# A change to a kernel

A Trainium2 kernel in Tile. Each change is traced through the code before it is run; then its result is given, and at the end why.

## The inputs

From the reference program:

~~~python
D_MODEL = 1024
BATCH = 1
SEQ = 1024
DEPTH = 1
CHUNK = 64
MEM_LEN = 256
CONV_DIM = D_MODEL
CONV_WIDTH = 3
SB_HEADS = 16
SB_HEAD_DIM = 64
SB_DIM = SB_HEADS * SB_HEAD_DIM
SB_BLOCK = 128
X_HEADS = 4
X_HEAD_DIM = 256
X_DIM = X_HEADS * X_HEAD_DIM
N_BRANCH = 3
D_FF = 4 * D_MODEL
EPS = 1e-6
IN_SPLITS = [CONV_DIM, CONV_DIM, CONV_DIM, SB_DIM, SB_DIM, SB_DIM, X_DIM, N_BRANCH * D_MODEL]
IN_COLS = int(sum(IN_SPLITS))
kernel_name = "hybrid_conv_stickbreaking_memxattn_block"
_drawn_inputs = setup_inputs
def setup_inputs(seed: int = 0) -> dict:
    key = jax.random.key(seed)
    ks = jax.random.split(key, 20)
    f32 = jnp.float32
    def nrm(k, shape, fan_in):
        return jax.random.normal(k, shape, f32) * (fan_in ** -0.5)
    def gain(k, shape):
        return 1.0 + 0.02 * jax.random.normal(k, shape, f32)
    L = DEPTH
    return {
        "x": jax.random.normal(ks[0], (BATCH, SEQ, D_MODEL), f32),
        "mem": jax.random.normal(ks[1], (BATCH, MEM_LEN, D_MODEL), f32),
        "g_mix": gain(ks[2], (L, D_MODEL)),
        "g_mem": gain(ks[3], (L, D_MODEL)),
        "w_in": nrm(ks[4], (L, D_MODEL, IN_COLS), D_MODEL),
        "conv_w": nrm(ks[5], (L, CONV_WIDTH, CONV_DIM), CONV_WIDTH),
        "w_conv_out": nrm(ks[6], (L, CONV_DIM, D_MODEL), CONV_DIM),
        "w_sb_out": nrm(ks[7], (L, SB_DIM, D_MODEL), SB_DIM),
        "q_norm_g": gain(ks[8], (L, X_HEAD_DIM)),
        "k_norm_g": gain(ks[9], (L, X_HEAD_DIM)),
        "w_mem_kv": nrm(ks[10], (L, D_MODEL, 2 * X_DIM), D_MODEL),
        "w_x_out": nrm(ks[11], (L, X_DIM, D_MODEL), X_DIM),
        "w_out": nrm(ks[12], (L, D_MODEL, D_MODEL), D_MODEL),
        "g_mlp": gain(ks[13], (L, D_MODEL)),
        "w_up": nrm(ks[14], (L, D_MODEL, D_FF), D_MODEL),
        "w_down": nrm(ks[15], (L, D_FF, D_MODEL), D_FF),
    }
def setup_inputs(seed=0):
    import zlib
    import numpy as np
    out = dict(_drawn_inputs(seed))
    spreads = {}
    factors = {'g_mix': 2.896, 'g_mem': 8.0, 'q_norm_g': 8.0, 'k_norm_g': 8.0, 'g_mlp': 12.154}
    for name, (base, spread) in spreads.items():
        noise = np.random.default_rng([zlib.crc32(name.encode()), seed]).standard_normal(out[name].shape)
        drawn = base * np.exp(spread * noise) if base else spread * noise
        out[name] = __import__('jax').numpy.asarray(drawn.astype(out[name].dtype))
    for name, factor in factors.items():
        out[name] = (out[name] * factor).astype(out[name].dtype)
    return out
~~~

## The kernel

This version passes the check below. Parts that the changes do not touch are left out, as marked.

~~~python
from contextlib import ExitStack
import numpy as np
import concourse.bass as bass
import concourse.tile as tile
from concourse import mybir
from concourse.masks import make_identity
from concourse._compat import with_exitstack
F32 = mybir.dt.float32
F32R = mybir.dt.float32r
AF = mybir.ActivationFunctionType
ALU = mybir.AluOpType
AX = mybir.AxisListType
P = 128
T = 1024
D = 1024
M = 256
KT = D // P
NPAIR = 8
NXH = 4
NM = M // P
FF = 4096
NQ = 4
EPS = 1e-6
C_CONV, C_GMIX, C_GMEM, C_GMLP, C_GQ, C_GK, C_N = 0, 24, 32, 40, 48, 50, 52
CT_H, CT_B, CT_C, CT_Q, CT_K, CT_XQ, CT_G = 0, 8, 16, 24, 32, 48, 56
N_PAGES = 40
def f32v(ap):
    return ap.bitcast(F32)
@with_exitstack
def block_kernel(ctx, tc, x, mem, small, w_in, w_v, w_kv, w_co, w_so, w_xo, w_out, w_up, w_dn, out):
    nc = tc.nc
    const = ctx.enter_context(tc.tile_pool(name="const", bufs=1))
    rawp = ctx.enter_context(tc.tile_pool(name="rawp", bufs=4))
    whlp = ctx.enter_context(tc.tile_pool(name="whlp", bufs=3))
    pgp = ctx.enter_context(tc.tile_pool(name="pgp", bufs=N_PAGES))
    stp = ctx.enter_context(tc.tile_pool(name="stp", bufs=8))
    hpp = ctx.enter_context(tc.tile_pool(name="hpp", bufs=3))
    ps_d = ctx.enter_context(tc.tile_pool(name="ps_d", bufs=3, space=bass.MemoryType.PSUM))
    ps_z = ctx.enter_context(tc.tile_pool(name="ps_z", bufs=2, space=bass.MemoryType.PSUM))
    ps_t = ctx.enter_context(tc.tile_pool(name="ps_t", bufs=2, space=bass.MemoryType.PSUM))
    ps_o = ctx.enter_context(tc.tile_pool(name="ps_o", bufs=1, space=bass.MemoryType.PSUM))
    dram = ctx.enter_context(tc.tile_pool(name="dram", bufs=1, space=bass.MemoryType.DRAM))
    uid = [0]
    def nm(s):
        uid[0] += 1
        return f"{s}_{uid[0]}"
    def page(dt=F32R, shape=(P, 1024)):
        return pgp.tile(list(shape), dt, tag="pg", name=nm("pg"))
    def stat(n):
        return stp.tile([P, n], F32, tag=f"st{n}", name=nm("st"))
    def pd():
        return ps_d.tile([P, 512], F32, tag="d", name=nm("d"))
    def pz():
        return ps_z.tile([P, 512], F32, tag="z", name=nm("z"))
    def pt():
        return ps_t.tile([P, 512], F32, tag="t", name=nm("t"))
    def po():
        return ps_o.tile([P, 512], F32, tag="o", name=nm("o"))
    def load(src):
        raw = rawp.tile([P, 1024], F32, tag="raw", name=nm("raw"))
        nc.sync.dma_start(out=raw, in_=src)
        return raw
    pin = [True]
    def split_w(raw, hl):
        a = nc.scalar.copy(hl[0], raw)
        b = nc.vector.tensor_tensor(out=hl[1], in0=raw, in1=f32v(hl[0]), op=ALU.subtract)
        if pin[0]:
            tc.keep_in_program_order(a)
            tc.keep_in_program_order(b)
    def halves(raw, paged=False):
        if paged:
            hl = (page(), page())
        else:
            w = whlp.tile([P, 2, 1024], F32R, tag="whl", name=nm("whl"))
            hl = (w[:, 0, :], w[:, 1, :])
        split_w(raw, hl)
        return hl
    def unit(src, paged=False):
        return halves(load(src), paged)
    def split(src, hi, lo, scale=None):
        if scale is None:
            nc.scalar.copy(hi, src)
            nc.vector.tensor_tensor(out=lo, in0=src, in1=f32v(hi), op=ALU.subtract)
        else:
            nc.scalar.activation(hi, src, AF.Copy, scale=scale)
            nc.vector.scalar_tensor_tensor(
                out=lo, in0=src, scalar=scale, in1=f32v(hi), op0=ALU.mult, op1=ALU.subtract
            )
    def mm3(ps, pairs):
        n = len(pairs)
        for i, ((ah, al), (bh, bl)) in enumerate(pairs):
            nc.tensor.matmul(ps, lhsT=ah, rhs=bh, start=i == 0, stop=False)
            nc.tensor.matmul(ps, lhsT=ah, rhs=bl, start=False, stop=False)
            nc.tensor.matmul(ps, lhsT=al, rhs=bh, start=False, stop=i == n - 1)
    def cut(hl, a, b):
        return (hl[0][:, a:b], hl[1][:, a:b])
    ident = const.tile([P, P], F32, name="ident")
    make_identity(nc, ident)
    sm = const.tile([P, C_N], F32, name="sm")
    nc.sync.dma_start(out=sm, in_=small)
    mhalf = const.tile([P, 8], F32, name="mhalf")
    nc.vector.memset(mhalf, -0.5)
    ones = const.tile([P, 1], F32, name="ones")
    nc.vector.memset(ones, 1.0)
    zero = const.tile([P, 1], F32, name="zero")
    nc.vector.memset(zero, 0.0)
    def rstd(ss, n, dim):
        a = stat(n)
        nc.vector.tensor_scalar(
            out=a, in0=ss, scalar1=1.0 / dim, scalar2=EPS, op0=ALU.mult, op1=ALU.add
        )
        r = stat(n)
        nc.gpsimd.tensor_tensor(out=r, in0=a, in1=mhalf[:, 0:n], op=ALU.pow)
        return r
    def normed(src):
        ss = stat(1)
        xn = page(F32)
        nc.scalar.activation(xn, src, AF.Square, accum_out=ss)
        r = rstd(ss, 1, D)
        nc.vector.tensor_scalar_mul(xn, src, r)
        return xn
    def load_rows(src, r0, n):
        tiles = []
        for i in range(n):
            t = page(F32)
            nc.sync.dma_start(out=t, in_=src[r0 + i * P : r0 + (i + 1) * P, :])
            tiles.append(t)
        return tiles
    def norm_transpose(rows, dst, gcol):
        n = len(rows) * P
        for k in range(KT):
            tp = pt()
            for i, r in enumerate(rows):
                nc.tensor.transpose(tp[:, i * P : (i + 1) * P], r[:, k * P : (k + 1) * P], ident)
            hi, lo = dst(k)
            split(tp[:, 0:n], hi, lo, scale=sm[:, gcol + k : gcol + k + 1])
            yield
    def run(gen):
        for _ in gen:
            pass
    def chain(*gens):
        for g in gens:
            yield from g
    def fill(gen, n):
        for _ in range(n):
            next(gen, None)
    def weave(a, b, n=1):
        for _ in a:
            fill(b, n)
        run(b)
    def mm3_steps(ps, pairs, cuts=2):
        n = len(pairs)
        for i, ((ah, al), (bh, bl)) in enumerate(pairs):
            nc.tensor.matmul(ps, lhsT=ah, rhs=bh, start=i == 0, stop=False)
            nc.tensor.matmul(ps, lhsT=ah, rhs=bl, start=False, stop=False)
            nc.tensor.matmul(ps, lhsT=al, rhs=bh, start=False, stop=i == n - 1)
            if (i + 1) % (n // cuts) == 0:
                yield
    def project_steps(w, th, done, cuts=2):
        ps = pd()
        yield from mm3_steps(
            ps, [(cut(w, k * P, (k + 1) * P), hx(k, th)) for k in range(KT)], cuts
        )
        done(ps)
    def project(w, th):
        got = []
        for _ in project_steps(w, th, got.append):
            pass
        return got[0]
    order = tc.keep_in_program_order
    def vec(out, a, op, b):
        order(nc.vector.tensor_tensor(out=out, in0=a, in1=b, op=op))
    def act(out, in_, f=AF.Copy, **kw):
        order(nc.scalar.activation(out, in_, f, **kw))
    def flat(t):
        return t.rearrange("p a b -> p (a b)")
    def pair(dt=F32):
        return page(dt, (P, 2, 512))
    def split_o(src, hi, lo):
        act(hi, src)
        vec(lo, src, ALU.subtract, f32v(hi))
    def split_pair(t):
        hi, lo = pair(F32R), pair(F32R)
        split_o(flat(t), flat(hi), flat(lo))
        return [(hi[:, j, :], lo[:, j, :]) for j in range(2)]
    def whl_pair(src):
        w = whlp.tile([P, 2, 1024], F32R, tag="whl", name=nm("whl"))
        split_o(src, w[:, 0, :], w[:, 1, :])
        return [cut((w[:, 0, :], w[:, 1, :]), j * 512, j * 512 + 512) for j in range(2)]
    def chain_mm(ps, a, b, first=False, last=False):
        n = len(a)
        for i, ((ah, al), (bh, bl)) in enumerate(zip(a, b)):
            go = dict(skip_group_check=not first)
            m_ = nc.tensor.matmul(ps, lhsT=ah, rhs=bh, start=first and i == 0, stop=False, **go)
            if i == 0:
                order(m_)
            nc.tensor.matmul(ps, lhsT=ah, rhs=bl, start=False, stop=False, **go)
            nc.tensor.matmul(ps, lhsT=al, rhs=bh, start=False, stop=i == n - 1, **go)
    class Seconds:
        def __init__(self, gcol, keep=None):
            self.gcol, self.keep = gcol, keep
            self.h = {n: [None] * 4 for n in ("11", "21", "12", "22", "t1", "t2", "t3", "t4")}
            self.raw, self.new, self.p22 = [None] * 4, [None] * 4, None
        def tile(self, rows, k, dst):
            tp = pt()
            for i, r in enumerate(rows):
                nc.tensor.transpose(tp[:, i * P : (i + 1) * P], r[:, k * P : (k + 1) * P], ident)
            nc.scalar.activation(dst, tp, AF.Copy, scale=sm[:, self.gcol + k : self.gcol + k + 1])
        def first(self, rows):
            for kk in range(4):
                raw = self.raw[kk] = pair()
                for j in range(2):
                    self.tile(rows, kk + 4 * j, raw[:, j, :])
                    yield
                hi, lo = pair(F32R), pair(F32R)
                split(flat(raw), flat(hi), flat(lo))
                self.h["11"][kk], self.h["21"][kk] = ((hi[:, j, :], lo[:, j, :]) for j in range(2))
        def second_a(self, rows, kk):
            r0, r1, ta = self.raw[kk], pair(), pair()
            for j in range(2):
                self.tile(rows, kk + 4 * j, r1[:, j, :])
            if self.keep:
                nc.gpsimd.dma_start(out=self.keep[kk // 2][:, kk % 2, :], in_=r1[:, 0, :])
            vec(ta[:, 0, :], r1[:, 0, :], ALU.subtract, r0[:, 0, :])
            vec(ta[:, 1, :], r1[:, 1, :], ALU.subtract, ta[:, 0, :])
            self.h["t1"][kk], self.h["t2"][kk] = split_pair(ta)
            vec(r0[:, 0, :], r1[:, 1, :], ALU.subtract, r1[:, 0, :])
            vec(r0[:, 1, :], r0[:, 1, :], ALU.subtract, ta[:, 1, :])
            self.new[kk] = r1
        def second_b(self, kk):
            self.h["t3"][kk], self.h["t4"][kk] = split_pair(self.raw[kk])
            if kk % 2 == 0:
                self.p22 = pair(F32R), pair(F32R)
            j = kk % 2
            self.h["22"][kk] = tuple(t_[:, j, :] for t_ in self.p22)
            split_o(self.new[kk][:, 1, :], *self.h["22"][kk])
    def col4(w):
        return [cut(w, kk * P, kk * P + P) for kk in range(4)]
    class Unit:
        def __init__(self, s1, s2, sec):
            self.s1_, self.s2_, self.h = s1, s2, sec.h
        def load(self):
            self.r1 = load(self.s1_)
            self.r2 = load(self.s2_)
        def w1(self):
            self.a11, self.a12 = whl_pair(self.r1)
        def w2(self):
            self.sa = pair()
            a21, a22 = self.r2[:, 0:512], self.r2[:, 512:1024]
            vec(self.sa[:, 1, :], a21, ALU.add, a22)
            vec(self.sa[:, 0, :], self.sa[:, 1, :], ALU.subtract, self.r1[:, 0:512])
            self.s2, self.s1 = whl_pair(flat(self.sa))
        def w3(self):
            sb = pair()
            vec(sb[:, 0, :], self.r1[:, 0:512], ALU.subtract, self.r2[:, 0:512])
            vec(sb[:, 1, :], self.r1[:, 512:1024], ALU.subtract, self.sa[:, 0, :])
            self.s3, self.s4 = whl_pair(flat(sb))
        def w4(self):
            w = pair(F32R)
            self.a22 = (w[:, 0, :], w[:, 1, :])
            split_o(self.r2[:, 512:1024], *self.a22)
        def half(self):
            return hpp.tile([P, 512], F32, tag="hp", name=nm("xh"))
        def p1(self):
            self.a, self.x0 = pd(), self.half()
            chain_mm(self.a, col4(self.a11), self.h["11"], first=True)
            act(self.x0, self.a)
        def p2(self):
            c = pz()
            chain_mm(c, col4(self.a12), self.h["21"], first=True, last=True)
            vec(self.dst(0, 0), c, ALU.add, self.x0)
            self.post(0, 0)
        def p6(self):
            chain_mm(self.a, col4(self.s2), self.h["t2"])
            self.xu = pair()
            act(self.xu[:, 0, :], self.a)
        def p5(self):
            self.c = pz()
            chain_mm(self.c, col4(self.s1), self.h["t1"], first=True)
            act(self.xu[:, 1, :], self.c)
        def p7(self):
            chain_mm(self.a, col4(self.s3), self.h["t3"])
            vec(self.dst(1, 1), self.a, ALU.add, self.xu[:, 1, :])
            self.post(1, 1)
        def p3(self):
            chain_mm(self.c, col4(self.s4), self.h["22"], last=True)
            vec(self.dst(0, 1), self.c, ALU.add, self.xu[:, 0, :])
            self.post(0, 1)
        def p4(self):
            chain_mm(self.a, col4(self.a22), self.h["t4"], last=True)
            self.direct(self.a)
        tiles = None
        def dst(self, i, j):
            if self.tiles is None:
                self.tiles = [None, None]
            if self.tiles[i] is None:
                self.tiles[i] = pair()
            return self.tiles[i][:, j, :]
        def post(self, i, j):
            pass
        def direct(self, a):
            act(self.dst(1, 0), a)
        def fin(self):
            pass
    def drive(U, extra):
        extra = iter(extra)
        def ex():
            next(extra, lambda: None)()
        NU = len(U)
        U[0].load()
        U[1].load()
        U[0].w1()
        U[1].w1()
        for u in range(2):
            ex()
            U[u].p1()
            ex()
            U[u].p2()
            U[u].w2()
        for u in range(2):
            ex()
            U[u].p6()
            ex()
            U[u].p5()
        for u in range(NU):
            un = U[u]
            nx = U[u + 1] if u + 1 < NU else None
            if u == 0:
                un.w3()
            if u < 2:
                un.w4()
            else:
                un.p1()
                U[u - 1].fin()
                un.w3()
                un.p2()
                un.w4()
            if u + 2 < NU:
                U[u + 2].load()
            if u >= 2:
                un.p6()
                un.p5()
            if u >= 1 and nx:
                nx.w1()
            un.p7()
            if u == 0:
                nx.w3()
            elif nx:
                nx.w2()
            un.p3()
            un.p4()
            if u == 0:
                un.fin()
        U[NU - 1].fin()
    q_scr = [[dram.tile([P, 1024], F32, name=f"qscr_{h}_{d2}") for d2 in range(2)] for h in range(NXH)]
    u_scr = [dram.tile([P, 1024], F32, name=f"uscr_{c}") for c in range(KT)]
    kv_scr = [[dram.tile([P, 1024], F32, name=f"kvscr_{n}_{i}") for i in range(NM)] for n in range(2)]
    h12_scr = [dram.tile([P, 2, 512], F32, name=f"h12scr_{i}") for i in range(2)]
    sec_h = Seconds(C_GMIX, h12_scr)
    def hx(k, th):
        return sec_h.h[("11", "12", "21", "22")[2 * (k // 4) + th]][k % 4]
    kv_w = {}
    def kv_load(cg):
        kv_w[cg] = [load(w_kv[cg, kp]) for kp in range(2)]
    def kv_split(cg):
        kv_w[cg] = [halves(r, kp == 1) for kp, r in enumerate(kv_w[cg])]
    def kv(cg):
        us = kv_w.pop(cg)
        to = kn if cg < 4 else vr
        for i in range(NM):
            ps = pd()[:, 0:256]
            yield from mm3_steps(
                ps,
                [
                    (cut(mem_t[k], i * P, (i + 1) * P), cut(us[k // 4], (k % 4) * 256, (k % 4) * 256 + 256))
                    for k in range(KT)
                ],
                4,
            )
            c0 = (cg % 4) * 256
            nc.scalar.copy(to[i][:, c0 : c0 + 256], ps)
    def k_norm(i):
        ss = stat(4)
        junk = page(F32)
        for h in range(NXH):
            nc.scalar.activation(
                junk[:, h * 256 : h * 256 + 256],
                kn[i][:, h * 256 : h * 256 + 256],
                AF.Square,
                accum_out=ss[:, h : h + 1],
            )
        r = rstd(ss, 4, 256)
        for h in range(NXH):
            nc.vector.tensor_scalar_mul(
                kn[i][:, h * 256 : h * 256 + 256], kn[i][:, h * 256 : h * 256 + 256], r[:, h : h + 1]
            )
        nc.gpsimd.dma_start(out=kv_scr[0][i], in_=kn[i])
    mrows = load_rows(mem, 0, NM)
    kv_load(0)
    kv_load(1)
    xrows = load_rows(x, 0, 4)
    mts = [normed(t) for t in mrows]
    mnt = [(page(), page()) for _ in range(2)]
    mem_t = [cut(mnt[k // 4], (k % 4) * M, (k % 4 + 1) * M) for k in range(KT)]
    kv_split(0)
    run(norm_transpose(mts, lambda k: mem_t[k], C_GMEM))
    kv_split(1)
    kv_load(2)
    kn = [page(F32) for _ in range(NM)]
    run(kv(0))
    rows0 = [normed(t) for t in xrows]
    kv_load(3)
    run(kv(1))
    xrows = load_rows(x, 512, 4)
    kv_split(2)
    weave(sec_h.first(rows0), kv(2))
    kv_split(3)
    kv_load(4)
    rows1 = [normed(t) for t in xrows]
    run(kv(3))
    kv_load(5)
    for i in range(NM):
        k_norm(i)
    del kn
    vr = [page(F32) for _ in range(NM)]
    for kk in range(4):
        kv_split(4 + kk)
        steps = kv(4 + kk)
        fill(steps, 4)
        if kk + 6 < 8:
            kv_load(kk + 6)
        sec_h.second_a(rows1, kk)
        run(steps)
    for i in range(NM):
        nc.gpsimd.dma_start(out=kv_scr[1][i], in_=vr[i])
    pin[0] = False
    class QUnit(Unit):
        def __init__(self, h):
            super().__init__(w_in[CT_XQ + 2 * h], w_in[CT_XQ + 2 * h + 1], sec_h)
            self.to = q_scr[h]
        def fin(self):
            for i in range(2):
                nc.gpsimd.dma_start(out=self.to[i], in_=flat(self.tiles[i]))
    def tap(c, j):
        return sm[:, C_CONV + 3 * c + j : C_CONV + 3 * c + j + 1]
    def taps(c, prod, cv, act, stt):
        act(cv, prod, AF.Copy, scale=tap(c, 2))
        for j in (1, 2):
            stt(
                out=cv[:, j:1024],
                in0=prod[:, 0 : 1024 - j],
                scalar=tap(c, 2 - j),
                in1=cv[:, j:1024],
                op0=ALU.mult,
                op1=ALU.add,
            )
    class HUnit(Unit):
        def __init__(self, c):
            super().__init__(w_in[CT_H + c], w_in[CT_H + c + 1], sec_h)
    class CUnit(Unit):
        def __init__(self, c, hu):
            super().__init__(w_in[CT_C + c], w_in[CT_C + c + 1], sec_h)
            self.c0, self.hu = c, hu
        def fin(self):
            self.cv = []
            for i in range(2):
                prod = flat(self.tiles[i])
                vec(prod, prod, ALU.mult, flat(self.hu.tiles[i]))
                cv = flat(self.hu.tiles[i])
                taps(self.c0 + i, prod, cv, act, lambda **kw: order(nc.vector.scalar_tensor_tensor(**kw)))
                self.cv.append(cv)
            self.tiles = self.hu.tiles = None
    class BUnit(Unit):
        def __init__(self, c, cu):
            super().__init__(w_in[CT_B + c], w_in[CT_B + c + 1], sec_h)
            self.c0, self.cu = c, cu
        def fin(self):
            for i in range(2):
                b = flat(self.tiles[i])
                vec(b, b, ALU.mult, self.cu.cv[i])
                nc.gpsimd.dma_start(out=u_scr[self.c0 + i], in_=b)
            self.cu.cv = self.tiles = None
    units = [QUnit(h) for h in range(NXH)]
    for c in range(2, KT, 2):
        hu = HUnit(c)
        cu = CUnit(c, hu)
        units += [hu, cu, BUnit(c, cu)]
    drive(units, [lambda kk=kk: sec_h.second_b(kk) for kk in range(4)])
    h12 = [load(t.rearrange("p a b -> p (a b)")) for t in h12_scr]
    kn = [page(F32) for _ in range(NM)]
    for i in range(NM):
        nc.sync.dma_start(out=kn[i], in_=kv_scr[0][i])
    for kk in range(4):
        if kk % 2 == 0:
            p12 = pair(F32R), pair(F32R)
        j = kk % 2
        sec_h.h["12"][kk] = tuple(t_[:, j, :] for t_ in p12)
        split_o(h12[kk // 2][:, j * 512 : j * 512 + 512], *sec_h.h["12"][kk])
    o_scr = [
        [dram.tile([P, 1024], F32, name=f"oscr_{b}_{k}") for k in range(KT)] for b in range(2)
    ]
    g_scr = [
        [dram.tile([P, 1024], F32, name=f"gscr_{b}_{k}") for k in range(KT)] for b in range(3)
    ]
    v_scr = [dram.tile([P, 4, 1024], F32, name=f"vscr_{c}") for c in range(2)]
    kx_t = [(page(), page()) for _ in range(2)]
    def kx(h, d2):
        dt_ = 2 * h + d2
        return cut(kx_t[dt_ // 4], (dt_ % 4) * M, (dt_ % 4 + 1) * M)
    def k_transpose():
        for dp in range(4):
            tp = pt()
            for d2 in range(2):
                for i in range(NM):
                    nc.tensor.transpose(
                        tp[:, d2 * M + i * P : d2 * M + (i + 1) * P],
# ... lines 517 to 520 left out
            for d2 in range(2):
                hi, lo = kx(dp, d2)
                split(tp[:, d2 * M : d2 * M + M], hi, lo, scale=sm[:, C_GK + d2 : C_GK + d2 + 1])
            yield
    def xq_load(h):
        return {"raw": [load(q_scr[h][d2]) for d2 in range(2)]}
    def xq_split(st):
        st["q"] = [(page(), page()) for _ in range(2)]
        sq = [page(F32) for _ in range(2)]
        for d2 in range(2):
            raw = st["raw"][d2]
            nc.scalar.activation(sq[d2], raw, AF.Square)
            split(raw, *st["q"][d2], scale=sm[:, C_GQ + d2 : C_GQ + d2 + 1])
        nc.gpsimd.tensor_tensor(out=sq[0], in0=sq[0], in1=sq[1], op=ALU.add)
        st["sq"] = sq[0]
    def xq_scale(st):
        sq = st["sq"]
        pss = pt()
        for t in range(8):
            nc.tensor.matmul(
                pss[:, t : t + 1], lhsT=sq[:, t * P : (t + 1) * P], rhs=ones, start=True, stop=True
            )
        r = rstd(pss[:, 0:8], 8, 256)
        st["sc"], st["nsc"] = stat(8), stat(8)
        nc.vector.tensor_scalar_mul(st["sc"], r, 1.0 / 16.0)
        nc.vector.tensor_scalar_mul(st["nsc"], r, -1.0 / 16.0)
    def x_scores(h, st, th):
        q, sc, nsc = st["q"], st["sc"], st["nsc"]
        p = page(F32, (P, 4, M))
        for tp2 in range(2):
            ps = pz()
            for t2 in range(2):
                t = 4 * th + 2 * tp2 + t2
# ... lines 554 to 577 left out
    def x_transpose(p):
        pT = (page(), page())
        for i in range(NM):
            tp = pt()
            for t4 in range(4):
                nc.tensor.transpose(tp[:, t4 * P : (t4 + 1) * P], p[:, t4, i * P : (i + 1) * P], ident)
            split(tp, pT[0][:, i * 512 : i * 512 + 512], pT[1][:, i * 512 : i * 512 + 512])
        return pT
    def x_values(h, th, pT):
        for d2 in range(2):
            ps = pd()
            c0 = h * 256 + d2 * P
            mm3(ps, [(cut(vx[i], c0, c0 + P), cut(pT, i * 512, i * 512 + 512)) for i in range(NM)])
            ob = hpp.tile([P, 512], F32, tag="hp", name=nm("ox"))
            nc.scalar.copy(ob, ps)
            nc.gpsimd.dma_start(out=o_scr[1][2 * h + d2][:, th * 512 : th * 512 + 512], in_=ob)
    def v_steps():
        us = [unit(w_v[0, kp], True) for kp in range(4)]
        for cg in range(2):
            un = []
            for j in range(8):
                if cg == 0 and j >= 4:
                    un.append(unit(w_v[1, j - 4], True))
                ps = pd()
                yield from mm3_steps(
                    ps,
# ... lines 604 to 611 left out
                vv = hpp.tile([P, 512], F32, tag="hp", name=nm("vv"))
                nc.scalar.copy(vv, ps)
                nc.gpsimd.dma_start(
                    out=v_scr[cg][:, :, j * P : (j + 1) * P], in_=vv.rearrange("p (a e) -> p a e", a=4)
                )
            us = un
    A, B = slice(0, 64), slice(64, 128)
    def sb_qk(p, st):
        ka, kb, la, lb = page(), page(), page(), page()
        w = unit(w_in[CT_K + p])
        for th in range(2):
            s = slice(th * 512, th * 512 + 512)
            def done(ps):
                nc.scalar.copy(ka[A, s], ps[A])
                nc.scalar.copy(kb[B, s], ps[B])
                nc.vector.tensor_tensor(out=la[A, s], in0=ps[A], in1=f32v(ka[A, s]), op=ALU.subtract)
                nc.vector.tensor_tensor(out=lb[B, s], in0=ps[B], in1=f32v(kb[B, s]), op=ALU.subtract)
            yield from project_steps(w, th, done)
# ... lines 630 to 633 left out
        for th in range(2):
            s = slice(th * 512, th * 512 + 512)
            def done(ps):
                nc.scalar.copy(qa[A, s], ps[A])
                nc.scalar.copy(qb[B, s], ps[B])
                nc.vector.tensor_tensor(out=qa[B, s], in0=ps[A], in1=f32v(qa[A, s]), op=ALU.subtract)
                nc.vector.tensor_tensor(out=qb[A, s], in0=ps[B], in1=f32v(qb[B, s]), op=ALU.subtract)
            yield from project_steps(w, th, done)
        st.update(q=(qa, qb), k=(ka, kb), kl=(la, lb))
    def sb_v(p):
        raw = load(v_scr[p // 4][:, p % 4, :])
        v = []
        for jh in range(2):
            vt = page(F32R, (P, 4, 2, P))
            to = vt.rearrange("p j h e -> p (j h) e")
            src = raw[:, jh * 512 : jh * 512 + 512].rearrange("p (a e) -> p a e", a=8)
            split(src, to[:, :, 0:64], to[:, :, 64:128])
            v.append(vt)
        return v
    ROWS = ((A, B), (B, A))
    def sb_weights(st, hd, i):
        q, kh, kl = st["q"][hd], st["k"][hd], st["kl"][hd]
        W = (i + 1) * P
        be, eo = page(F32), page(F32)
# ... lines 658 to 696 left out
    def sb_values(st, hd, g, aT):
# ... lines 698 to 710 left out
        tmp = hpp.tile([P, 512], F32, tag="hp", name=nm("tmp"))
# ... lines 712 to 716 left out
    def gate_steps(b, d):
        w = unit(w_in[CT_G + 8 * b + d])
        g = page(F32)
        for th in range(2):
            yield from project_steps(
                w,
                th,
                lambda ps: nc.scalar.activation(g[:, th * 512 : th * 512 + 512], ps, AF.Sigmoid),
            )
        nc.gpsimd.dma_start(out=g_scr[b][d], in_=g)
    u0 = []
    def conv_steps(c):
# ... lines 729 to 745 left out
        for th in range(2):
            s = slice(th * 512, th * 512 + 512)
            def done(ps):
                nc.vector.tensor_tensor(out=cv[:, s], in0=ps, in1=cv[:, s], op=ALU.mult)
                if c == 0:
                    split(cv[:, s], u0[0][0][:, s], u0[0][1][:, s])
                else:
                    nc.gpsimd.dma_start(out=u_scr[c][:, s], in_=cv[:, s])
# ... lines 754 to 758 left out
    vr = [load(kv_scr[1][i]) for i in range(NM)]
# ... lines 760 to 771 left out
        p1 = x_scores(h, st0, 1)
# ... lines 773 to 787 left out
    def flush(n):
        while todo and todo[0][0] <= step[0] - n:
            todo.pop(0)[1]()
    step = [0]
    u = []
    for p in range(NPAIR):
        st, nxt = nxt, {}
        st.update(p=p)
# ... lines 796 to 806 left out
        for hd in range(2):
            aT = {}
            for i in range(8):
                be = sb_weights(st, hd, i)
                if hd == 0 and i == 0:
                    st["v"] = sb_v(p)
                def tail_t(st=st, hd=hd, i=i, be=be, aT=aT):
                    if "o" not in st:
                        st["o"] = page(F32)
                    if i % 2 == 0:
                        aT[i // 2] = [page(F32R, (P, 2, 2, 256)) for _ in range(i // 2 + 1)]
                    sb_transpose(be, i, aT[i // 2])
                todo.append((step[0] + 2, tail_t))
                if i % 2:
                    todo.append((step[0] + 3, lambda st=st, hd=hd, g=i // 2, aT=aT: sb_values(st, hd, g, aT.pop(g))))
                seen += weight[i]
                goal = nfill * seen // total
                half = (goal - used + 1) // 2
                fill(more, half)
                todo.sort(key=lambda e: e[0])
                flush(0)
                fill(more, goal - used - half)
                used = goal
                step[0] += 1
                if p == NPAIR - 1 and hd == 1 and i in (3, 5, 6, 7):
                    u.append(unit(u_scr[1 + len(u)], True))
        if p + 1 < NPAIR:
            run(more)
    while todo:
        todo.pop(0)[1]()
        fill(more, 1)
    while len(u) < KT - 1:
        u.append(unit(u_scr[1 + len(u)], True))
    run(more)
    u = u0 + u
    m = []
# ... lines 843 to 845 left out
    for b, wsrc in ((0, w_co), (1, w_so), (2, w_xo)):
        ob, ob_next = ob_next, []
        for d in range(KT):
            if b < 2:
                ob_next.append(unit(o_scr[b][d], True))
            if b == 0:
                m.append(page(F32))
            if b == 2 and d >= 6:
                wo.append(unit(w_out[0, d - 6], True))
            g = load(g_scr[b][d])
            w = unit(wsrc[d])
            for th in range(2):
                s = slice(th * 512, th * 512 + 512)
                ps = pd()
                mm3(ps, [(cut(w, k * P, (k + 1) * P), cut(ob[k], th * 512, th * 512 + 512)) for k in range(KT)])
                if b == 0:
                    nc.vector.tensor_tensor(out=m[d][:, s], in0=ps, in1=g[:, s], op=ALU.mult)
                else:
                    nc.vector.tensor_tensor(out=g[:, s], in0=ps, in1=g[:, s], op=ALU.mult)
                    nc.vector.tensor_tensor(out=m[d][:, s], in0=m[d][:, s], in1=g[:, s], op=ALU.add)
                if b == 2:
                    t_ = page(F32R, (P, 2, 512))
                    mT[d, th] = (t_[:, 0, :], t_[:, 1, :])
                    split(m[d][:, s], t_[:, 0, :], t_[:, 1, :])
    acc = [None] * 8
    rows = []
    sec_f = Seconds(C_GMLP)
    x_scr = [dram.tile([P, 1024], F32, name=f"xscr_{t}") for t in range(8)]
    f_scr = {
        (n, q): dram.tile([P, 4, 512], F32, name=f"fscr_{n}_{q}")
# ... lines 876 to 878 left out
    for ch in range(2):
        s = slice(ch * 512, ch * 512 + 512)
        while len(wo) < 4 * ch + 4:
            wo.append(unit(w_out[ch, len(wo) - 4 * ch], True))
        for t in range(8):
            th, i = t // 4, t % 4
            if ch == 0:
                acc[t] = page(F32)
                nc.sync.dma_start(out=acc[t], in_=x[t * P : (t + 1) * P, :])
            ps = pd()
            steps = mm3_steps(
                ps,
                [
# ... lines 892 to 895 left out
            )
            if ch == 1 and t == 5:
                more = sec_f.first(rows[0:4])
            if ch == 1 and t >= 5:
                for _ in steps:
                    fill(more, 1)
            run(steps)
            nc.vector.tensor_tensor(out=acc[t][:, s], in0=ps, in1=acc[t][:, s], op=ALU.add)
            if ch == 1:
                rows.append(normed(acc[t]))
                nc.gpsimd.dma_start(out=x_scr[t], in_=acc[t])
    run(more)
    class FUnit(Unit):
        def __init__(self, u):
            super().__init__(w_up[u], w_up[16 + u], sec_f)
            self.u = u
        def post(self, i, j):
            t_ = self.dst(i, j)
            act(t_, t_, AF.Relu)
            act(t_, t_, AF.Square)
        def direct(self, a):
            t_ = self.dst(1, 0)
            act(t_, a, AF.Relu)
            act(t_, t_, AF.Square)
        def fin(self):
            (fa, fb), fc = self.tiles, pair()
            self.put("11", fa[:, 0, :])
            self.put("22", fb[:, 1, :])
            vec(fc[:, 0, :], fa[:, 1, :], ALU.add, fb[:, 1, :])
            vec(fc[:, 1, :], fc[:, 0, :], ALU.subtract, fa[:, 0, :])
            self.put("s1", fc[:, 0, :])
            self.put("s2", fc[:, 1, :])
            vec(fa[:, 1, :], fa[:, 0, :], ALU.subtract, fa[:, 1, :])
            self.put("s3", fa[:, 1, :])
            self.put("12", fb[:, 0, :])
            s4 = self.half()
            vec(s4, fb[:, 0, :], ALU.subtract, fc[:, 1, :])
            self.put("s4", s4)
        def put(self, n, t_):
            nc.gpsimd.dma_start(out=f_scr[n, self.u // 4][:, self.u % 4, :], in_=t_)
    late = rows[4:8]
    drive(
        [FUnit(u) for u in range(16)],
        [lambda kk=kk: sec_f.second_a(late, kk) for kk in range(4)]
        + [lambda kk=kk: sec_f.second_b(kk) for kk in range(4)],
    )
    NAMES = ("11", "s1", "s2", "s4", "s3", "12", "22")
    TO = ((0, 0), (4, 1), (0, 1), (0, 1), (4, 1), (0, 0), (4, 0))
    PARTS = 7 * NQ
    blk, raws, fst, sec, tt = {}, {}, {}, {}, {}
    def block(q, kh, dh):
        got = []
        for kp in range(2):
            t_ = pair()
            nc.sync.dma_start(out=flat(t_), in_=w_dn[kh, dh, q, kp])
            got.append(t_)
        blk[q, kh, dh] = got
    def fetch(n):
        q, j = divmod(n, 7)
        if j == 0:
            block(q, 0, 0)
        raws[n] = [
            load(f_scr[NAMES[j], q][:, 2 * kp : 2 * kp + 2, :].rearrange("p a b -> p (a b)")) for kp in range(2)
        ]
        if j == 1:
            block(q, 0, 1)
        if j == 2:
            block(q, 1, 1)
        if j == 5:
            block(q, 1, 0)
    def prep(n, kp):
        q, j = divmod(n, 7)
        b = {c: blk[q, c // 10 - 1, c % 10 - 1][kp] for c in (11, 12, 21, 22) if (q, c // 10 - 1, c % 10 - 1) in blk}
        if j == 1:
            tt[q, kp] = pair()
        t_ = tt.get((q, kp))
        if j == 1:
            vec(flat(t_), flat(b[12]), ALU.subtract, flat(b[11]))
        elif j == 2:
            vec(flat(t_), flat(b[22]), ALU.subtract, flat(t_))
        elif j == 4:
            vec(flat(b[12]), flat(b[22]), ALU.subtract, flat(b[12]))
        elif j == 6:
            vec(flat(t_), flat(b[21]), ALU.subtract, flat(t_))
        src = {0: b.get(11), 1: t_, 2: t_, 3: b.get(22), 4: b.get(12), 5: b.get(21), 6: t_}[j]
        sec.setdefault(n, []).extend(split_pair(src))
        fst.setdefault(n, []).extend(whl_pair(raws[n][kp]) if kp == 0 else split_pair(raws[n][kp].rearrange("p (a b) -> p a b", a=2)))
    fetch(0)
    fetch(1)
    prep(0, 0)
    prep(0, 1)
    for t in range(8):
        acc[t] = page(F32)
        nc.gpsimd.dma_start(out=acc[t], in_=x_scr[t])
    for n in range(PARTS):
        q, j = divmod(n, 7)
        if n + 2 < PARTS:
            fetch(n + 2)
        if j == 0:
            banks_a = [pd(), pd(), pd(), po()]
        if j in (1, 5):
            banks_c = [pz(), pz(), pt(), pt()]
        banks = banks_a if j in (0, 2, 4, 6) else banks_c
        t0, dh = TO[j]
        s = slice(dh * 512, dh * 512 + 512)
        for i in range(4):
            chain_mm(
                banks[i],
                [cut(hl, i * P, i * P + P) for hl in fst[n]],
                sec[n],
                first=j in (0, 1, 5),
                last=j in (3, 5, 6),
            )
            if n + 1 < PARTS and i % 2 == 0:
                prep(n + 1, i // 2)
            vec(acc[t0 + i][:, s], banks[i], ALU.add, acc[t0 + i][:, s])
            if q == NQ - 1 and j >= 3:
                nc.sync.dma_start(out=out[(t0 + i) * P : (t0 + i + 1) * P, s], in_=acc[t0 + i][:, s])
def _layout(i):
    def cols(w):
        return w.reshape(8, P, -1, P).transpose(2, 1, 0, 3).reshape(-1, P, 1024)
    def rows(w, cg, n=2):
        return w.reshape(8 // n, n, P, cg, 1024 // n).transpose(3, 0, 2, 1, 4).reshape(cg, 8 // n, P, 1024)
    def per_part(v):
        return v.reshape(-1, P).T
# ... lines 1021 to 1042 left out
def kernel(**inputs):
    import concourse.bacc as _bacc
    from concourse.bass_utils import run_bass_kernel_spmd as _run
    nc = _bacc.Bacc("TRN2", target_bir_lowering=False, num_devices=1)
    arrays, args = {}, []
    for name, v in _layout(inputs).items():
        v = np.ascontiguousarray(v)
        arrays[f"in_{name}"] = v
        args.append(
            nc.dram_tensor(f"in_{name}", v.shape, mybir.dt.from_np(v.dtype), kind="ExternalInput").ap()
        )
    args.append(nc.dram_tensor("out_0", (T, D), F32, kind="ExternalOutput").ap())
# ... lines 1055 to 1059 left out
~~~

## The check

Each version is built for the chip and then run in the instruction-level simulator with its race detector on. The run must end, and the outputs must be finite and agree with the reference within bounds. A version can fail by a data race, a semaphore race, a deadlock, NaN or inf, wrong values, a read of memory that it has not written, or a refusal by the build. The simulator fills memory that was never written with NaN and refuses most reads of bytes that still belong to an earlier tile. Tile gives a tile its slot at its first write; tiles of one tag take their slots in the order in which the code first writes them, while other ready work may be reordered; a deadlock over slots is found when the kernel is built.

## Change 1, to the kernel above

~~~diff
--- before.py
+++ after.py
@@ -176,9 +176,15 @@
         return t.rearrange("p a b -> p (a b)")
     def pair(dt=F32):
         return page(dt, (P, 2, 512))
+    owed = []
+    def settle():
+        while owed:
+            lo, src, hi = owed.pop(0)
+            vec(lo, src, ALU.subtract, f32v(hi))
     def split_o(src, hi, lo):
         act(hi, src)
-        vec(lo, src, ALU.subtract, f32v(hi))
+        settle()
+        owed.append((lo, src, hi))
     def split_pair(t):
         hi, lo = pair(F32R), pair(F32R)
         split_o(flat(t), flat(hi), flat(lo))
@@ -189,6 +195,7 @@
         return [cut((w[:, 0, :], w[:, 1, :]), j * 512, j * 512 + 512) for j in range(2)]
     def chain_mm(ps, a, b, first=False, last=False):
         n = len(a)
+        settle()
         for i, ((ah, al), (bh, bl)) in enumerate(zip(a, b)):
             go = dict(skip_group_check=not first)
             m_ = nc.tensor.matmul(ps, lhsT=ah, rhs=bh, start=first and i == 0, stop=False, **go)
@@ -259,10 +266,11 @@
             w = pair(F32R)
             self.a22 = (w[:, 0, :], w[:, 1, :])
             split_o(self.r2[:, 512:1024], *self.a22)
+        bank = staticmethod(pd)
         def half(self):
             return hpp.tile([P, 512], F32, tag="hp", name=nm("xh"))
         def p1(self):
-            self.a, self.x0 = pd(), self.half()
+            self.a, self.x0 = self.bank(), self.half()
             chain_mm(self.a, col4(self.a11), self.h["11"], first=True)
             act(self.x0, self.a)
         def p2(self):
@@ -302,56 +310,55 @@
             act(self.dst(1, 0), a)
         def fin(self):
             pass
-    def drive(U, extra):
-        extra = iter(extra)
-        def ex():
-            next(extra, lambda: None)()
+    def drive(U, hooks, late=None):
         NU = len(U)
-        U[0].load()
-        U[1].load()
-        U[0].w1()
-        U[1].w1()
-        for u in range(2):
-            ex()
-            U[u].p1()
-            ex()
-            U[u].p2()
-            U[u].w2()
-        for u in range(2):
-            ex()
-            U[u].p6()
-            ex()
-            U[u].p5()
-        for u in range(NU):
+        pairs = [(1, u) for u in range(4)] + [(2, 0), (2, 1), (3, 0), (3, 1)]
+        for u in range(2, NU):
+            pairs += [(k, u) for k in ((1, 2, 3) if u >= 4 else (2, 3))]
+        def prep(n):
+            if n < len(pairs):
+                k, u = pairs[n]
+                getattr(U[u], f"w{k}")()
+        def hook(n, i):
+            hooks.get((n, i), lambda: None)()
+        for u in range(4):
+            U[u].r1 = load(U[u].s1_)
+        for n in range(2):
+            prep(n)
+        hook(-1, 0)
+        U[3].bank = po
+        done = None
+        for n, (k, u) in enumerate(pairs):
             un = U[u]
-            nx = U[u + 1] if u + 1 < NU else None
-            if u == 0:
-                un.w3()
-            if u < 2:
-                un.w4()
-            else:
-                un.p1()
-                U[u - 1].fin()
-                un.w3()
-                un.p2()
-                un.w4()
-            if u + 2 < NU:
-                U[u + 2].load()
-            if u >= 2:
-                un.p6()
-                un.p5()
-            if u >= 1 and nx:
-                nx.w1()
-            un.p7()
-            if u == 0:
-                nx.w3()
-            elif nx:
-                nx.w2()
-            un.p3()
-            un.p4()
-            if u == 0:
-                un.fin()
-        U[NU - 1].fin()
+            first, second = ((un.p1, un.p2), (un.p6, un.p5), (un.p7, un.p3))[k - 1]
+            final = n == len(pairs) - 1
+            if final and late:
+                late(0)
+            first()
+            prep(n + 2)
+            if n == 1:
+                U[0].load()
+            if n + 1 < len(pairs) and pairs[n + 1][0] == 3:
+                v = pairs[n + 1][1]
+                U[v].w4()
+                if v + 2 < NU:
+                    U[v + 2].load()
+            hook(n, 0)
+            if n == 2:
+                U[1].load()
+            if final and late:
+                late(1)
+            second()
+            if done:
+                done.fin()
+                done = None
+            hook(n, 1)
+            if k == 3:
+                if final and late:
+                    late(2)
+                un.p4()
+                done = un
+        done.fin()
     q_scr = [[dram.tile([P, 1024], F32, name=f"qscr_{h}_{d2}") for d2 in range(2)] for h in range(NXH)]
     u_scr = [dram.tile([P, 1024], F32, name=f"uscr_{c}") for c in range(KT)]
     kv_scr = [[dram.tile([P, 1024], F32, name=f"kvscr_{n}_{i}") for i in range(NM)] for n in range(2)]
@@ -368,7 +375,7 @@
         us = kv_w.pop(cg)
         to = kn if cg < 4 else vr
         for i in range(NM):
-            ps = pd()[:, 0:256]
+            ps = pz()[:, 0:256]
             yield from mm3_steps(
                 ps,
                 [
@@ -418,22 +425,21 @@
     kv_load(4)
     rows1 = [normed(t) for t in xrows]
     run(kv(3))
-    kv_load(5)
     for i in range(NM):
         k_norm(i)
     del kn
     vr = [page(F32) for _ in range(NM)]
-    for kk in range(4):
-        kv_split(4 + kk)
-        steps = kv(4 + kk)
-        fill(steps, 4)
-        if kk + 6 < 8:
-            kv_load(kk + 6)
-        sec_h.second_a(rows1, kk)
-        run(steps)
-    for i in range(NM):
-        nc.gpsimd.dma_start(out=kv_scr[1][i], in_=vr[i])
-    pin[0] = False
+    kv_split(4)
+    run(kv(4))
+    def kv_late(cg):
+        kv_split(cg)
+        if cg + 1 < 8:
+            kv_load(cg + 1)
+        run(kv(cg))
+        if cg == 7:
+            for i in range(NM):
+                nc.gpsimd.dma_start(out=kv_scr[1][i], in_=vr[i])
+            pin[0] = False
     class QUnit(Unit):
         def __init__(self, h):
             super().__init__(w_in[CT_XQ + 2 * h], w_in[CT_XQ + 2 * h + 1], sec_h)
@@ -485,7 +491,17 @@
         hu = HUnit(c)
         cu = CUnit(c, hu)
         units += [hu, cu, BUnit(c, cu)]
-    drive(units, [lambda kk=kk: sec_h.second_b(kk) for kk in range(4)])
+    def a_(kk, cg=None):
+        def go():
+            sec_h.second_a(rows1, kk)
+            if cg:
+                kv_late(cg)
+        return go
+    def b_(sec, kk):
+        return lambda: sec.second_b(kk)
+    hooks = {(-1, 0): lambda: kv_load(5), (0, 1): a_(0, 5), (1, 0): a_(1), (1, 1): a_(2, 6), (2, 0): a_(3), (2, 1): lambda: kv_late(7)}
+    hooks.update({(4 + kk // 2, kk % 2): b_(sec_h, kk) for kk in range(4)})
+    drive(units, hooks)
     h12 = [load(t.rearrange("p a b -> p (a b)")) for t in h12_scr]
     kn = [page(F32) for _ in range(NM)]
     for i in range(NM):
@@ -496,6 +512,7 @@
         j = kk % 2
         sec_h.h["12"][kk] = tuple(t_[:, j, :] for t_ in p12)
         split_o(h12[kk // 2][:, j * 512 : j * 512 + 512], *sec_h.h["12"][kk])
+    settle()
     o_scr = [
         [dram.tile([P, 1024], F32, name=f"oscr_{b}_{k}") for k in range(KT)] for b in range(2)
     ]
@@ -934,11 +951,10 @@
         def put(self, n, t_):
             nc.gpsimd.dma_start(out=f_scr[n, self.u // 4][:, self.u % 4, :], in_=t_)
     late = rows[4:8]
-    drive(
-        [FUnit(u) for u in range(16)],
-        [lambda kk=kk: sec_f.second_a(late, kk) for kk in range(4)]
-        + [lambda kk=kk: sec_f.second_b(kk) for kk in range(4)],
-    )
+    hooks = {
+        at: lambda kk=kk: sec_f.second_a(late, kk) for kk, at in enumerate(((0, 1), (1, 0), (1, 1), (2, 0)))
+    }
+    hooks.update({(4 + kk // 2, kk % 2): b_(sec_f, kk) for kk in range(4)})
     NAMES = ("11", "s1", "s2", "s4", "s3", "12", "22")
     TO = ((0, 0), (4, 1), (0, 1), (0, 1), (4, 1), (0, 0), (4, 0))
     PARTS = 7 * NQ
@@ -969,6 +985,7 @@
         if j == 1:
             tt[q, kp] = pair()
         t_ = tt.get((q, kp))
+        settle()
         if j == 1:
             vec(flat(t_), flat(b[12]), ALU.subtract, flat(b[11]))
         elif j == 2:
@@ -980,10 +997,13 @@
         src = {0: b.get(11), 1: t_, 2: t_, 3: b.get(22), 4: b.get(12), 5: b.get(21), 6: t_}[j]
         sec.setdefault(n, []).extend(split_pair(src))
         fst.setdefault(n, []).extend(whl_pair(raws[n][kp]) if kp == 0 else split_pair(raws[n][kp].rearrange("p (a b) -> p a b", a=2)))
-    fetch(0)
-    fetch(1)
-    prep(0, 0)
-    prep(0, 1)
+    def ahead(i):
+        if i == 0:
+            fetch(0)
+            fetch(1)
+        else:
+            prep(0, i - 1)
+    drive([FUnit(u) for u in range(16)], hooks, ahead)
     for t in range(8):
         acc[t] = page(F32)
         nc.gpsimd.dma_start(out=acc[t], in_=x_scr[t])
~~~

### Trace

1. The hunks, in order.
 - `split_o` now writes `hi`, settles the previous debt, and queues its own `lo` subtraction in `owed`; `chain_mm` calls `settle()` first.
 - `Unit.bank` defaults to `pd`, and `p1` takes `self.bank()`.
 - `drive` is rewritten over a list `pairs`, with two-step lookahead on `whl`, hooks, `U[3].bank = po` and `late`.
 - `kv` takes `pz` instead of `pd`.
 - The kv 5 to 7 groups move into hooks through `kv_late`; `second_a` and `second_b` become hooks.
 - `settle()` is added after the h12 splits and inside the last `prep`.
 - `ahead` moves `fetch(0)`, `fetch(1)` and `prep(0, ·)` into the end of the second drive.

2. The order of `pairs`: n0..n3 = (1,0)..(1,3); n4, n5 = (2,0), (2,1); n6, n7 = (3,0), (3,1); n8 (2,2), n9 (3,2), n10 (2,3), n11 (3,3), n12 (1,4), n13 (2,4), n14 (3,4), then three per unit. U2 and U3 do have a `w1`, since `(1, u) for u in range(4)` covers them.

3. Is a `lo` half ever read before its deferred write is issued? Split halves go to `chain_mm`, which settles before its first matmul. `hx` readers come after the explicit `settle()` following the h12 loop. The kv matmuls read `mem_t` and `halves` results, written through `split` and `split_w`, which do not defer. No reader is left without its writer.

4. Is a source overwritten while owed? `second_a` queues `ta` and then rewrites `r0`, a different page whose own split in `first` was immediate. `w2` and `w3` only read `sa` afterwards. The last `prep` rewrites `t_` and `b[12]` in place, but `settle()` stands before those `vec` calls. The deferred values stay right.

5. Operands against readiness. `prep(n + 2)` at n=0 is U2.w1 and at n=1 U3.w1, reading the r1 tiles loaded up front. At n=1 `U[0].load()` reloads r1 and loads r2, before U0.w2 at n=2. `U[1].load()` at n=2 precedes U1.w2 at n=3. U2.load at n=5 precedes U2.w2 at n=6; U3.load at n=6 precedes n=8; U4.load at n=8 precedes U4.w1 at n=10. `w3` reads `sa`: U0.w3 at n=4 follows w2 at n=2. `w4` runs one pair before `p4`. t1/t2 are complete at hook (2,0), before `p6` at n=4; t3/t4/22 are complete at hook (5,1), before `p7` at n=6.

6. Can the four `rawp` slots deadlock? Four r1 tiles fill them. `kv_load(5)` needs r1_0 and r1_1: the first `lo` is settled inside prep(1), the second at the first `chain_mm`, and neither waits for kv 5. kv 6 then takes two of the slots left by r1_2 and kv 5. `U[0].load()` takes the free slot and r1_3's; that `lo` is settled inside `second_a(1)`. kv 7 takes kv 6's slots. `U[1].load()` at n=2 waits for `kv_split(7)` at hook (2,1), and its first consumer is at n=3. The sync queue already holds the kv 7 loads ahead of it. Later each `load` follows the `w3` and `w4` of the unit it replaces; the last `lo` is settled without needing the new load. No cycle.

7. `whlp`, three slots. At pair n, tiles n, n+1 and n+2 are live, and n-1 was released by its second product. A kv hook comes after the second product: at (0,1) live are w1_1, w1_2 and kv 5; prep(3) then reuses kv 5's slot after its matmuls. (1,1) and (2,1) repeat this: kv 6 takes w1_1's slot and kv 7 takes w1_2's. At n=4, U0.w3 takes w1_3's. Three suffice.

8. PSUM. U0, U1 and U2 hold the three `pd` banks from `p1` to `p4`, so a kv request for `pd` at hook (0,1) onward would endanger the scheme; `ps = pz()[:, 0:256]` moves it away. U3 holds the one `po` bank until n11. U4's `pd` at n12 finds U0's bank, freed after n6. `pz`: in n0..n3 and kv each use is short; n4 and n5 hold both banks for `self.c`, freed by `p3` at n6 and n7, with no other `pz` request between. U2 asks at n8. `second_a` uses only `pt`. Each long accumulation has its own bank, so no `first_mm` clears another's bits, the hazard the Trainium skill's PSUM page describes.

9. Pages, 40 slots, first drive. At entry: mnt 4, vr 2, raw 4, 11/21 halves 8, rows1 4 = 22. Through n1: two unit tiles and three `second_a` nets of 3 give 33. At n2: U0's `sa` gives 34, and `second_a(3)` asks for r1, ta, hi, lo: 38. Then rows1 and ta go (33), U2's tile comes (34), kv 7 peaks at 36, and mnt and vr leave 28. n3 ends at 30.

10. Continuing: at n4 xu0, sb0, two split pages and p22's two peak at 36, settling to 32 after hook (4,1). At n5 xu1, sb1, a22_0 and `second_b(2)` peak near 37, leaving 35: 28 of halves, 4 tiles, 2 xu, 1 a22. n6: U0's second tile 36, U2's `sa` 37, U1's a22 38; `p3` and `p4` bring 36. n7 peaks at 38 with sb2, then falls. From n12, an H/C/B group adds at most about 7 to 28. The peak is 38, below 40.

11. Second drive: no mnt or vr, and `fin` adds one `fc` page after others have gone (36 at n7). In the last pair, does `ahead` overflow? By then 11/21 and t1/t2 (16 pages) have had their last use, so 12 of halves remain; block's 4 and prep's 6 fit easily. U15's raws were finished by `w3` and `w4`, whose last `lo` is settled in `first()` after `late(0)`; the fetch DMAs merely wait. f_scr for q=0 was written by units 0 to 3 long before.

12. Names and `fin` order. `bank = staticmethod(pd)` calls without self, and `U[3].bank = po` is an instance attribute, so also without self. `prep` inside `drive` is local; `ahead` calls the outer one, defined before the call. C.fin runs after B's `p2`, setting `cv` before B.fin reads it; `done.fin()` closes the last unit. `kv_w[5..7]` are each loaded before their split. `hpp` holds x0 only within a pair, plus `s4`.

13. Omitted lines (`conv_steps`, `sb_qk` and others) are not decided here; they start after `settle()`.

14. Weighing: no fault was found. The riskiest access is the late `lo` read by the matmuls, closed by `settle()` at the head of `chain_mm`; next is the page peak of 38 against 40 and the `pd` banks, closed by kv's move to `pz`. The forecast is that the version passes.

Verdict before the run: it passes the check (chance of passing: 85 in 100).

### Result

The version passed the check. It also gave the right result on a Trainium2 chip.

## Why change 1 passed

A near version deadlocked:

~~~text
DeadlockException: Deadlock detected!
Tile d_199_1036 (needed by I-1037, InstMatmult from kernel.py::154) is waiting for a slot of tag 'd' of pool 'ps_d' (bufs=3); all of that tag's slots are held by d_138_700, d_156_819, d_182_965.
Tile raw_221_1196 (needed by I-1197, InstDMACopy from kernel.py::61) is waiting for a slot of tag 'raw' of pool 'rawp' (bufs=4); all of that tag's slots are held by raw_159_837, raw_160_839, raw_192_1009, raw_193_1011.
If the tiles on a line above must be live at the same time, raise bufs= for their tag or give some of them another tag.
  line 1072, in kernel: with tile.TileContext(nc) as tc:
~~~

From that version to this one:

~~~diff
--- before.py
+++ after.py
@@ -267,8 +267,9 @@
             self.a22 = (w[:, 0, :], w[:, 1, :])
             split_o(self.r2[:, 512:1024], *self.a22)
+        bank = staticmethod(pd)
         def half(self):
             return hpp.tile([P, 512], F32, tag="hp", name=nm("xh"))
         def p1(self):
-            self.a, self.x0 = pd(), self.half()
+            self.a, self.x0 = self.bank(), self.half()
             chain_mm(self.a, col4(self.a11), self.h["11"], first=True)
             act(self.x0, self.a)
@@ -326,4 +327,5 @@
             prep(n)
         hook(-1, 0)
+        U[3].bank = po
         done = None
         for n, (k, u) in enumerate(pairs):
@@ -374,5 +376,5 @@
         to = kn if cg < 4 else vr
         for i in range(NM):
-            ps = pd()[:, 0:256]
+            ps = pz()[:, 0:256]
             yield from mm3_steps(
                 ps,
@@ -511,4 +513,5 @@
         sec_h.h["12"][kk] = tuple(t_[:, j, :] for t_ in p12)
         split_o(h12[kk // 2][:, j * 512 : j * 512 + 512], *sec_h.h["12"][kk])
+    settle()
     o_scr = [
         [dram.tile([P, 1024], F32, name=f"oscr_{b}_{k}") for k in range(KT)] for b in range(2)
~~~

The tightest place is PSUM tag `d`, three banks. U0, U1 and U2 each take one in `p1` and keep it until `p4`; U0's `p4` comes only at n=6. Any fourth `pd()` request before that waits on work that the code writes after it.

The near version made that request. The matmul in its message matches the first one of `mm3_steps` (counting lines from the diff header), and counting the `nm` calls through the printed code gives number 199 to the first bank of kv 7. `kv_late(7)` runs at hook (2,1), after U2's `p1`, while `d_138_700`, `d_156_819` and `d_182_965` are held by U0, U1 and U2, by the same count. The `raw` line is likely a consequence: U2's load waits for U0's raws, whose `w3` and `w4` are written after the stuck matmul.

`ps = pz()[:, 0:256]` moves kv to a two-bank tag whose uses are all short until n=4. U3's `p1` at n=3 would be the next fourth request; `bank = staticmethod(pd)` and `U[3].bank = po` give it the free `o` bank. kv 7 alone moved: not run. The other added line, `settle()`, asks for no bank. The deciding rule, that a tile waits while all its tag's slots are held, comes from the message.

The trace in hindsight. The forecast was right. Step 8 decided it: it counts three `pd` holders, gives U3 the `po` bank until n11 and names kv's move to `pz`. It leaves the spot loose; at hook (0,1) two `d` banks are still free and at (1,1) one, so kv 7 at (2,1) is the first to stick.

The recounts agree on 22 pages at entry, 38 at n6 and n7, three `whlp` tiles and 12 halves left in the last pair. The 38 at n2 and the 36 at n4 are upper counts: `rows1` and U0's `sa` are last read before the last of those pages is written. One detail of step 11 is false, without harm: U15's `w4` runs in the pair (2, 15), and the `chain_mm` of that pair's `p5` settles its `lo`, before `late(0)` and not in the `first()` after it.

The build settles the slot doubts of steps 6 to 11, and the passing run the deferred `lo` writes of steps 3 and 4. Step 13 left the omitted lines undecided.

To carry over. When a schedule keeps several accumulations open at once, count the banks of their tag at every hook and later `p1` before the first release. Where that count leaves no bank free, let work slotted in between draw on another tag.
